# A change to a kernel

A Trainium2 kernel in raw Bass. Each change is traced through the code before it is run; then its result is given, and at the end why.

## The inputs

From the reference program:

~~~python
D_MODEL = 1024
BATCH = 1
SEQ = 256
DEPTH = 1
HEAD_DIM = 64
SB_HEADS = 8
SB_WIDTH = SB_HEADS * HEAD_DIM
RG_BLOCKS = 4
RG_BLOCK_DIM = 64
RG_WIDTH = RG_BLOCKS * RG_BLOCK_DIM
CA_HEADS = 4
CA_WIDTH = CA_HEADS * HEAD_DIM
D_MIX = SB_WIDTH + RG_WIDTH + CA_WIDTH
D_IN = 3 * SB_WIDTH + 2 * RG_WIDTH + CA_WIDTH
IN_SPLITS = (SB_WIDTH, 2 * SB_WIDTH, 3 * SB_WIDTH, 3 * SB_WIDTH + RG_WIDTH, 3 * SB_WIDTH + 2 * RG_WIDTH)
MEM_LEN = 256
CONV_WIDTH = 4
LRU_C = 8.0
SB_BLOCK = 128
N_EXPERTS = 64
TOP_K = 8
N_GROUPS = 8
TOPK_GROUPS = 4
D_EXPERT = 256
D_SHARED = 256
ROUTED_SCALE = 2.5
RMS_EPS = 1e-6
kernel_name = 'hybrid_stickbreak_rglru_memxattn_moe'
_drawn_inputs = setup_inputs
def setup_inputs(seed: int = 0) -> dict:
    key = jax.random.key(seed)
    ks = jax.random.split(key, 28)
    f = jnp.float32
    L = DEPTH
    def nrm(k, shape, fan_in):
        return jax.random.normal(k, shape, f) * fan_in ** -0.5
    def gain(k, shape):
        return 1.0 + 0.02 * jax.random.normal(k, shape, f)
    def small(k, shape):
        return 0.02 * jax.random.normal(k, shape, f)
    u = jax.random.uniform(ks[11], (L, RG_WIDTH), f, 0.9, 0.999)
    a0 = u ** (1.0 / LRU_C)
    lru_lambda = jnp.log(a0) - jnp.log1p(-a0)
    return {
        'x': jax.random.normal(ks[0], (BATCH, SEQ, D_MODEL), f),
        'mem': jax.random.normal(ks[1], (BATCH, MEM_LEN, D_MODEL), f),
        'norm_mix_g': gain(ks[2], (L, D_MODEL)),
        'norm_mem_g': gain(ks[3], (L, D_MODEL)),
        'w_in': nrm(ks[4], (L, D_MODEL, D_IN), D_MODEL),
        'conv_w': nrm(ks[5], (L, CONV_WIDTH, RG_WIDTH), CONV_WIDTH),
        'conv_b': small(ks[6], (L, RG_WIDTH)),
        'w_rgate': nrm(ks[7], (L, RG_BLOCKS, RG_BLOCK_DIM, RG_BLOCK_DIM), RG_BLOCK_DIM),
        'b_rgate': small(ks[8], (L, RG_WIDTH)),
        'w_igate': nrm(ks[9], (L, RG_BLOCKS, RG_BLOCK_DIM, RG_BLOCK_DIM), RG_BLOCK_DIM),
        'b_igate': small(ks[10], (L, RG_WIDTH)),
        'lru_lambda': lru_lambda,
        'w_mem_kv': nrm(ks[12], (L, D_MODEL, 2 * CA_WIDTH), D_MODEL),
        'q_norm_g': gain(ks[13], (L, HEAD_DIM)),
        'k_norm_g': gain(ks[14], (L, HEAD_DIM)),
        'g_out_sb': gain(ks[15], (L, SB_WIDTH)),
        'g_out_rg': gain(ks[16], (L, RG_WIDTH)),
        'g_out_ca': gain(ks[17], (L, CA_WIDTH)),
        'w_out': nrm(ks[18], (L, D_MIX, D_MODEL), D_MIX),
        'norm_ffn_g': gain(ks[19], (L, D_MODEL)),
        'w_router': nrm(ks[20], (L, D_MODEL, N_EXPERTS), D_MODEL),
        'router_bias': 0.01 * jax.random.normal(ks[21], (L, N_EXPERTS), f),
        'w_gate_e': nrm(ks[22], (L, N_EXPERTS, D_MODEL, D_EXPERT), D_MODEL),
        'w_up_e': nrm(ks[23], (L, N_EXPERTS, D_MODEL, D_EXPERT), D_MODEL),
        'w_down_e': nrm(ks[24], (L, N_EXPERTS, D_EXPERT, D_MODEL), D_EXPERT),
        'w_gate_sh': nrm(ks[25], (L, D_MODEL, D_SHARED), D_MODEL),
        'w_up_sh': nrm(ks[26], (L, D_MODEL, D_SHARED), D_MODEL),
        'w_down_sh': nrm(ks[27], (L, D_SHARED, D_MODEL), D_SHARED),
    }
def setup_inputs(seed=0):
    import zlib
    import numpy as np
    out = dict(_drawn_inputs(seed))
    spreads = {}
    factors = {'b_rgate': 3.591, 'b_igate': 2.779}
    for name, (base, spread) in spreads.items():
        noise = np.random.default_rng([zlib.crc32(name.encode()), seed]).standard_normal(out[name].shape)
        drawn = base * np.exp(spread * noise) if base else spread * noise
        out[name] = __import__('jax').numpy.asarray(drawn.astype(out[name].dtype))
    for name, factor in factors.items():
        out[name] = (out[name] * factor).astype(out[name].dtype)
    return out
~~~

## The kernel

This version passes the check below. Parts that the changes do not touch are left out, as marked.

~~~python
import concourse.bass as bass
from concourse import mybir
from contextlib import ExitStack
def hybrid_decoder_layer(
    nc: bass.Bass,
    x, mem, norm_mix_g, norm_mem_g, w_in, conv_w, conv_b, w_rgate, b_rgate, w_igate, b_igate, lru_lambda,
    w_mem_kv, q_norm_g, k_norm_g, g_out_sb, g_out_rg, g_out_ca, w_out, norm_ffn_g, w_router, router_bias,
    w_gate_e, w_up_e, w_down_e, w_gate_sh, w_up_sh, w_down_sh, out,
):
    F32, F32R, BF16, I32 = mybir.dt.float32, mybir.dt.float32r, mybir.dt.bfloat16, mybir.dt.int32
    ALU = mybir.AluOpType
    ACT = mybir.ActivationFunctionType
    AX = mybir.AxisListType
    P = 128
    _, SEQ, D = x.shape
    NT = SEQ // P
    KD = D // P
    HD = 64
    SB, RG, CA = 512, 256, 256
    SB_HEADS, CA_HEADS = SB // HD, CA // HD
    NE, GROUPS, DE = w_router.shape[2], 8, w_gate_e.shape[3]
    EG = NE // GROUPS
    KH = DE // P
    SLOTS = 64
    PAIRS = NE // 2
    EPS = 1e-6
    HUGE = 3.0e38
    SCALE = HD ** -0.5
    RING = 4
    KB = 1024
# ... lines 31 to 50 left out
    xn = at("xn", o_ring, [P, NT, D])
    memn = at("memn", o_ring + 8 * KB, [P, NT, D])
    x_in = at("x_in", o_ring + 24 * KB, [P, NT, D])
    hT = at("hT", o_ring + 48 * KB, [P, KD, SEQ])
# ... lines 55 to 57 left out
    ca_sq = at("ca_sq", o_ring + 68 * KB, [P, 2, NT, CA])
# ... lines 59 to 62 left out
    s_sg = at("s_sg", o_A + 24 * KB, [P, NT, DE])
    s_h = at("s_h", o_A + 26 * KB, [P, NT, KH, P])
# ... lines 65 to 99 left out
    x1 = at("x1", o_O, [P, NT, D])
# ... lines 101 to 104 left out
    rbias = rt("rbias", [P, NE])
    top8 = rt("top8", [P, NT, GROUPS, 8])
    gtop = rt("gtop", [P, NT, 8])
    grep = rt("grep", [P, NT, 16])
    rt = Space(o_O + 12 * KB)
    score = rt("score", [P, NT, NE])
    choice = rt("choice", [P, NT, NE])
    rt = Space(o_O + 12 * KB + 2080 + 6 * KB)
    cand = rt("cand", [P, NT, NE])
    repl = rt("repl", [P, NT, NE])
    gatew = rt("gatew", [P, NT, NE])
# ... lines 116 to 119 left out
    S = [rt(f"S{b}", [P, SEQ], F32R) for b in range(2)]
# ... lines 121 to 123 left out
    ident = r("ident", [P, P])
# ... lines 125 to 127 left out
    vecs = r("vecs", [42, P])
    vec = r("vec", [P, 42])
# ... lines 130 to 133 left out
    picked = r("picked", [P, NT, NE], BF16)
    posm = r("posm", [P, NT, NE])
    gates2 = r("gates2", [P, NT, PAIRS, 4], F32R)
    stat = r("stat", [P, 16])
# ... lines 138 to 143 left out
    grp = r("grp", [P, NT, 16])
# ... lines 145 to 147 left out
    MIX, MEM, GOUT, CW, CB, BR, BI, LAM, QN, KN = 0, 8, 16, 24, 32, 34, 36, 38, 40, 41
    with ExitStack() as ctx:
        ps = ctx.enter_context(nc.psum_tensor("ps", [P, 8, 512], F32))
        U, T, Y, ACC = 0, 1, (2, 3), (4, 5, 6, 7)
        (
            x_loaded, mem_loaded, vec_loaded, wg_loaded, wV_loaded, kv_loaded, wo_loaded, x1_loaded,
            gffn_loaded, rt_loaded, rb_loaded, consts, zeroed, ssq_act, std_act, xn_dve, vec_ps, vec_dve,
            xT_ps, xT_act, xT_dve, memT_ps, memT_act, memT_dve, unit_ps, unit_act, unit_dve, conv_dve, z_ps,
            bc_act, mask_pool, w_dve, wT_ps, wT_act, o_ps, yT_dve, lam_act, lam_dve, gelu_dve, gelu_act,
            rg_act, camax_dve, cap_dve, oca_ps, oca_dve, yrg_dve, ysq_act, wo_ps, x1_dve, x2T_ps, x2T_act,
            x2T_dve, split_act, split_dve, rt_ps, score_act, route_dve, count_ps, cum_dve, s_gu_ps,
            s_sg_act, s_h_dve, s_hT_ps, s_hT_dve, s_down_ps, pick_dve, gather_ps, xg_act, xg_dve, gu_ps,
            sg_act, h_dve, hT_ps, hTs_dve, pt_ps, S_act, gslot_dve, y_ps, yhi_act, ylo_dve, scatter_ps,
# ... lines 161 to 167 stand in the diff
            memT_ps memT_act memT_dve unit_ps unit_act unit_dve conv_dve z_ps bc_act mask_pool w_dve
            wT_ps wT_act o_ps yT_dve lam_act lam_dve gelu_dve gelu_act rg_act camax_dve cap_dve oca_ps
            oca_dve yrg_dve ysq_act wo_ps x1_dve x2T_ps x2T_act x2T_dve split_act split_dve rt_ps
            score_act route_dve count_ps cum_dve s_gu_ps s_sg_act s_h_dve s_hT_ps s_hT_dve s_down_ps
            pick_dve gather_ps xg_act xg_dve gu_ps sg_act h_dve hT_ps hTs_dve pt_ps S_act gslot_dve y_ps
# ... lines 173 to 179 stand in the diff
        gu_loaded = [ctx.enter_context(nc.semaphore(f"gu_loaded{i}")) for i in range(RING)]
        d_loaded = [ctx.enter_context(nc.semaphore(f"d_loaded{i}")) for i in range(RING)]
        block = ctx.enter_context(nc.Block())
# ... lines 183 to 199 left out
        ACT_K, DVE_K = [0, 1, 4, 5], [2, 3, 6, 7]
# ... lines 201 to 207 left out
        def load_expert(sp, n_slot, gate_src, up_src, down_src):
            sp.dma_start(ring_gu[n_slot][:, 0], gate_src.rearrange("(p k) n -> p k n", k=KD)).then_inc(gu_loaded[n_slot], 16)
            sp.dma_start(ring_gu[n_slot][:, 1], up_src.rearrange("(p k) n -> p k n", k=KD)).then_inc(gu_loaded[n_slot], 16)
            sp.dma_start(ring_d[n_slot][:], down_src.rearrange("(p k) n -> p k n", k=KH)).then_inc(d_loaded[n_slot], 16)
        @block.sync
        def _(sp):
            def cols(c, n):
                return w_in[0][:, c:c + n].rearrange("(k p) n -> p k n", p=P)
            sp.dma_start(x_in[:], x[0].rearrange("(t p) d -> p t d", p=P)).then_inc(x_loaded, 16)
# ... lines 217 to 219 left out
            for v, n in ((norm_mix_g[0], 8), (norm_mem_g[0], 8), (g_out_sb[0], 4), (g_out_rg[0], 2), (g_out_ca[0], 2),
                         (conv_w[0].rearrange("t c -> (t c)"), 8), (conv_b[0], 2), (b_rgate[0], 2), (b_igate[0], 2),
                         (lru_lambda[0], 2)):
                sp.dma_start(vecs[at_row:at_row + n, :], rows(v, n)).then_inc(vec_loaded, 16)
                at_row += n
            for i, v in enumerate((q_norm_g[0], k_norm_g[0])):
                for half in range(2):
                    sp.dma_start(vecs[QN + i:QN + i + 1, half * HD:(half + 1) * HD], rows(v, 1)).then_inc(vec_loaded, 16)
            for g in range(4):
                sp.dma_start(wA[g][:], cols(256 * g, 256)).then_inc(wA_loaded[g], 16)
            sp.dma_start(mem_in[:], mem[0].rearrange("(t p) d -> p t d", p=P)).then_inc(mem_loaded, 16)
            sp.dma_start(wV[:], cols(2 * SB, SB)).then_inc(wV_loaded, 16)
            for g in (2, 0, 1):
                if g == 0:
                    sp.dma_start(w_kv[:], w_mem_kv[0].rearrange("(k p) n -> p k n", p=P)).then_inc(kv_loaded, 16)
                sp.dma_start(wR[g][:], cols(3 * SB + 256 * g, 256)).then_inc(wR_loaded[g], 16)
            sp.wait_ge(unit_ps, 8)
            sp.dma_start(wo[:], w_out[0].rearrange("(k p) n -> p k n", p=P)).then_inc(wo_loaded, 16)
            sp.wait_ge(xT_ps, 4)
            load_expert(sp, 1, w_gate_e[0, 0], w_up_e[0, 0], w_down_e[0, 0])
            sp.wait_ge(o_ps, SB_HEADS)
            load_expert(sp, 0, w_gate_sh[0], w_up_sh[0], w_down_sh[0])
            sp.wait_ge(unit_ps, 20)
            for e in (1, 2):
                load_expert(sp, slot(e), w_gate_e[0, e], w_up_e[0, e], w_down_e[0, e])
            sp.wait_ge(s_down_ps, 1)
            load_expert(sp, slot(3), w_gate_e[0, 3], w_up_e[0, 3], w_down_e[0, 3])
            sp.wait_ge(cum_dve, 1)
            with sp.Fori(0, (NE - 4) // 4) as i:
                for half in range(2):
                    p = 2 * i + half
                    done = nc.sync.value_load(cum[0:1, bass.ds(2 * p + 2, 1)], min_val=0, max_val=NE)
                    sp.wait_ge(ov_gu_ps, 2 * done + 1)
                    sp.wait_ge(gu_ps, 2 * p + 2)
                    for side in range(2):
                        e = 4 * i + 2 * half + side + 4
                        n = slot(2 * half + side)
                        sp.dma_start(ring_gu[n][:, 0], w_gate_e[0, bass.ds(e, 1)].rearrange("o (p k) n -> p (o k) n", k=KD)).then_inc(gu_loaded[n], 16)
                        sp.dma_start(ring_gu[n][:, 1], w_up_e[0, bass.ds(e, 1)].rearrange("o (p k) n -> p (o k) n", k=KD)).then_inc(gu_loaded[n], 16)
                    sp.wait_ge(y_ps, 2 * p + 2)
                    for side in range(2):
# ... lines 261 to 270 stand in the diff
            def link(ins):
                chain[0] += 1
                ins.then_inc(pool_chain, 1)
                pool.wait_ge(pool_chain, chain[0])
# ... lines 275 to 280 stand in the diff
            link(pool.memset(ones_b[:], 1.0))
            link(pool.memset(zeros[:], 0.0))
            link(pool.memset(xpad[:, :, 0:3], 0.0))
# ... lines 284 to 289 left out
            pool.memset(grp[:], HUGE).then_inc(consts, 1)
# ... lines 291 to 295 left out
            pool.memset(stat[:, 15:16], 0.0).then_inc(zeroed, 1)
# ... lines 297 to 307 left out
            pool.dma_start(x1[:], x[0].rearrange("(t p) d -> p t d", p=P)).then_inc(x1_loaded, 16)
            pool.wait_ge(o_ps, SB_HEADS)
            pool.dma_start(w_rt[:], w_router[0].rearrange("(p k) e -> p k e", k=KD)).then_inc(rt_loaded, 16)
            pool.dma_start(rbias[:], router_bias[0].partition_broadcast(P)).then_inc(rb_loaded, 16)
            pool.wait_ge(ysq_act, 4)
            link(pool.tensor_tensor(y_sq[:, 0:2, :], y_sq[:, 0:2, :], y_sq[:, 2:4, :], ALU.add))
            pool.tensor_tensor(y_sq[:, 0, :], y_sq[:, 0, :], y_sq[:, 1, :], ALU.add).then_inc(ysum_pool, 1)
            pool.wait_ge(unit_ps, 26)
            pool.dma_start(g_ffn[:], norm_ffn_g[0].partition_broadcast(P)).then_inc(gffn_loaded, 16)
            for k in (4, 6):
                pool.wait_ge(ysq_act, k + 2)
                pool.tensor_tensor(y_sq[:, k, :], y_sq[:, k, :], y_sq[:, k + 1, :], ALU.add).then_inc(ysum_pool, 1)
            pool.wait_ge(s_gu_ps, 2)
# ... lines 321 to 324 left out
        def _(act):
            chain = [0]
            def link(ins):
                chain[0] += 1
                ins.then_inc(act_chain, 1)
                act.wait_ge(act_chain, chain[0])
            def squares(src, col, n0):
                for t in range(NT):
                    if n0 + t:
                        act.wait_ge(ssq_act, n0 + t)
                    nc.scalar.activation(ps[:, 6:8, :], src[:, t, :].rearrange("p (a b) -> p a b", a=2), ACT.Square,
                                         accum_out=stat[:, col + t:col + t + 1]).then_inc(ssq_act, 1)
# ... lines 337 to 342 stand in the diff
            for w, t in ((w_rgate, wg_r), (w_igate, wg_i)):
                wv = w[0].rearrange("(j two) c d -> two c j d", two=2)
                for half in range(2):
                    act.dma_start(t[half * HD:(half + 1) * HD], wv[half]).then_inc(wg_loaded, 16)
            act.wait_ge(vec_dve, 1)
            for k in ACT_K:
                act.wait_ge(xT_ps, k // 2 + 1)
                nc.scalar.mul(hT[:, k, :], ps[:, k // 2, k % 2 * SEQ:(k % 2 + 1) * SEQ], vec[:, MIX + k:MIX + k + 1]).then_inc(xT_act, 1)
            act.wait_ge(mem_loaded, 16)
            squares(mem_in, 4, 2)
            root(4, 4)
            act.wait_ge(lam_dve, 1)
            nc.scalar.activation(lam[:, 1, :], lam[:, 0, :], ACT.Exp).then_inc(lam_act, 1)
            def evac(n):
# ... lines 357 to 360 left out
                elif n < 10:
                    nc.scalar.copy(v_sb[:, n - 8, :], b).then_inc(unit_act, 1)
                elif n < 12:
                    nc.scalar.copy(ca_raw[:, 0, n - 10, :], b[:, 0:CA]).then_inc(unit_act, 1)
                elif n < 14:
# ... lines 366 to 371 left out
                else:
                    dst, bias = (rg_r, BR) if n == 20 else (rg_i, BI)
                    link(nc.scalar.activation(dst[:, 0, :], b[:, 0:SEQ], ACT.Sigmoid, bias=vec[:, bias:bias + 1]))
                    nc.scalar.activation(dst[:, 1, :], b[:, SEQ:2 * SEQ], ACT.Sigmoid,
                                         bias=vec[:, bias + 1:bias + 2]).then_inc(unit_act, 1)
            def evac_x2T(t):
                act.wait_ge(x2T_ps, 2 * t + 1)
                nc.scalar.copy(xn2T[:, 0:4, t * P:(t + 1) * P],
                               ps[:, 2 * t, :].rearrange("p (k q) -> p k q", k=4)).then_inc(x2T_act, 1)
            def square_and_gain(k):
                nc.scalar.activation(y_sq[:, k, :], yT[:, k, :], ACT.Square).then_inc(ysq_act, 1)
                nc.scalar.mul(yT[:, k, :], yT[:, k, :], vec[:, GOUT + k:GOUT + k + 1]).then_inc(yg_act, 1)
            for kind, n in walk:
                if kind == "unit" and owner[n] == "act":
                    evac(n)
                elif kind == "memT":
                    for k in ACT_K:
                        act.wait_ge(memT_ps, k // 2 + 1)
                        nc.scalar.mul(memT[:, k, :], ps[:, 4 + k // 2, k % 2 * SEQ:(k % 2 + 1) * SEQ],
                                      vec[:, MEM + k:MEM + k + 1]).then_inc(memT_act, 1)
                elif kind == "z":
# ... lines 393 to 396 left out
                    nc.scalar.activation(beta[n % 2][:], zb, ACT.Sigmoid, scale=SCALE).then_inc(bc_act, 1)
                    nc.scalar.activation(keep[n % 2][:], zb, ACT.Sigmoid, scale=-SCALE).then_inc(bc_act, 1)
# ... lines 399 to 401 left out
                elif kind == "ca_norm":
                    act.wait_ge(ca_ss_dve, 1)
                    nc.scalar.activation(ca_rs[:], ca_rs[:], ACT.Sqrt).then_inc(ca_rt_act, 1)
# ... lines 405 to 412 left out
            nc.scalar.activation(rg_g[:], rg_g[:], ACT.Sigmoid, scale=2.0 * 0.7978845608028654).then_inc(gelu_act, 1)
# ... lines 414 to 432 left out
            nc.scalar.activation(rg_t[:], rg_t[:], ACT.Sqrt, scale=-1.0).then_inc(rg_act, 1)
            for g in range(3):
# ... lines 435 to 439 left out
                nc.scalar.activation(g_rs[:, g, :], g_rs[:, g, :], ACT.Sqrt).then_inc(g_rt_act, 1)
            for t in range(NT):
                act.wait_ge(x1_dve, 8 + 4 * t)
                act.wait_ge(ssq_act, 4 + t)
                nc.scalar.activation(ps[:, 4 + 2 * t:6 + 2 * t, :], x1[:, t, :].rearrange("p (a b) -> p a b", a=2),
# ... lines 445 to 461 stand in the diff
            def overflow(p):
                lo = nc.scalar.value_load(cum[0:1, bass.ds(2 * p, 1)], min_val=0, max_val=NE)
                hi = nc.scalar.value_load(cum[0:1, bass.ds(2 * p + 2, 1)], min_val=0, max_val=NE)
                with nc.scalar.If(hi > lo):
                    with nc.scalar.Fori(lo, hi) as j:
# ... lines 467 to 472 left out
                        nc.scalar.activation(e_sg[:], ps[:, U, 0:DE], ACT.Silu).then_inc(ov_sg_act, 1)
# ... lines 474 to 478 left out
            def octets(it, gather_last):
                for j in range(8):
                    p, o, q, ob = 8 * it + j, 2 * it + j // 4, j % 4, j // 4
                    act.wait_ge(gu_ps, 2 * p + 2)
                    nc.scalar.activation(e_sg[:], ps[:, U, 0:DE], ACT.Silu).then_inc(sg_act, 1)
# ... lines 484 to 501 left out
        def _(dve):
            chain = [0]
            def link(ins):
                chain[0] += 1
                ins.then_inc(dve_chain, 1)
                dve.wait_ge(dve_chain, chain[0])
            def mean_eps(col, n_ssq):
                dve.wait_ge(ssq_act, n_ssq)
                nc.vector.tensor_scalar(stat[:, col + 2:col + 4], stat[:, col:col + 2], 1.0 / D, EPS, ALU.mult,
                                        ALU.add).then_inc(xn_dve, 1)
            def scale_rows(src, dst, col, n_std):
                dve.wait_ge(std_act, n_std)
                link(nc.vector.reciprocal(stat[:, col + 2:col + 4], stat[:, col + 2:col + 4]))
                for t in range(NT):
                    nc.vector.tensor_scalar(dst[:, t, :], src[:, t, :], stat[:, col + 2 + t:col + 3 + t], None,
                                            ALU.mult).then_inc(xn_dve, 1)
            mean_eps(0, 2)
            scale_rows(x_in, xn, 0, 1)
            dve.wait_ge(vec_ps, 1)
            nc.vector.tensor_copy(vec[:], ps[:, 5, 0:42]).then_inc(vec_dve, 1)
            dve.wait_ge(vec_dve, 1)
            for k in DVE_K:
                dve.wait_ge(xT_ps, k // 2 + 1)
                nc.vector.tensor_scalar(hT[:, k, :], ps[:, k // 2, k % 2 * SEQ:(k % 2 + 1) * SEQ], vec[:, MIX + k:MIX + k + 1], None,
                                        ALU.mult).then_inc(xT_dve, 1)
            mean_eps(4, 4)
            scale_rows(mem_in, memn, 4, 2)
            link(nc.vector.tensor_scalar(lam[:, 2, :], vec[:, LAM:LAM + 2], -1.0, None, ALU.mult))
            nc.vector.tensor_tensor(lam[:, 0, :], vec[:, LAM:LAM + 2], lam[:, 2, :], ALU.min).then_inc(lam_dve, 1)
            def log1p():
                dve.wait_ge(lam_act, 1)
                e = lam[:, 1, :]
                link(nc.vector.tensor_scalar(lam[:, 3, :], e, 2.0, None, ALU.add))
                link(nc.vector.reciprocal(lam[:, 3, :], lam[:, 3, :]))
# ... lines 536 to 538 left out
                link(nc.vector.tensor_scalar(lam[:, 5, :], lam[:, 4, :], 2.0 / (2 * terms + 1), 2.0 / (2 * terms - 1),
                                             ALU.mult, ALU.add))
# ... lines 541 to 547 left out
            def evac(n):
                dve.wait_ge(unit_ps, n + 1)
                b = ps[:, n % 4, :]
                if n < 8:
                    dst, src = qk[:, n, :], b[:, 0:SEQ]
                elif n < 10:
                    dst, src = v_sb[:, n - 8, :], b
                elif n < 12:
                    dst, src = ca_raw[:, 0, n - 10, :], b[:, 0:CA]
                elif n < 14:
                    link(nc.vector.tensor_copy(v_ca[:, n - 12, :], b[:, CA:2 * CA]))
                    dst, src = ca_raw[:, 1, n - 12, :], b[:, 0:CA]
                elif n < 16:
                    dst, src = xpad[:, n - 14, 3:3 + SEQ], b[:, 0:SEQ]
                elif n < 18:
                    dst, src = gate[:, n - 16, :], b[:, 0:SEQ]
                else:
                    j = n - 18
                    nc.vector.tensor_scalar(qkca[:, 2 * j:2 * j + 2, :], b.rearrange("p (c q) -> p c q", c=2),
                                            vec[:, QN + j:QN + j + 1], None, ALU.mult).then_inc(unit_dve, 1)
                    return
                nc.vector.tensor_copy(dst, src).then_inc(unit_dve, 1)
# ... lines 570 to 589 left out
            for kind, n in walk:
                if kind == "unit" and owner[n] == "dve":
                    evac(n)
                elif kind == "memT":
                    for k in DVE_K:
                        dve.wait_ge(memT_ps, k // 2 + 1)
                        nc.vector.tensor_scalar(memT[:, k, :], ps[:, 4 + k // 2, k % 2 * SEQ:(k % 2 + 1) * SEQ],
                                                vec[:, MEM + k:MEM + k + 1], None, ALU.mult).then_inc(memT_dve, 1)
                elif kind == "z":
# ... lines 599 to 603 left out
                    nc.vector.tensor_tensor_scan(rs[:, 0:P][:, ::-1], kp[:, 0:P][:, ::-1], zeros[:, 0:P], 1.0,
                                                 ALU.mult, ALU.add).then_inc(dve_chain, 1)
                    nc.vector.tensor_tensor_scan(rs[:, P + 1:NZ + 1][:, ::-1], kp[:, P:NZ][:, ::-1], zeros[:], 1.0,
                                                 ALU.mult, ALU.add).then_inc(dve_chain, 1)
                    chain[0] += 2
                    dve.wait_ge(dve_chain, chain[0])
# ... lines 610 to 623 left out
                elif kind == "ca_square":
# ... lines 625 to 629 left out
                    nc.vector.tensor_scalar(ca_rs[:], ca_rs[:], 1.0 / HD, EPS, ALU.mult, ALU.add).then_inc(ca_ss_dve, 1)
                elif kind == "ca_norm":
                    dve.wait_ge(ca_rt_act, 1)
                    link(nc.vector.reciprocal(ca_rs[:], ca_rs[:]))
                    heads = ca_raw[:].rearrange("p a t (h d) -> p (a t h) d", d=HD)
                    nc.vector.tensor_tensor(heads, heads, ca_rs[:].rearrange("p a t h -> p (a t h)").unsqueeze(2)
                                            .to_broadcast([P, 2 * NT * CA_HEADS, HD]), ALU.mult).then_inc(ca_rs_dve, 1)
# ... lines 637 to 658 left out
            def mean_square(g, width):
                dve.wait_ge(unit_ps, SUMS[g] + 1)
                nc.vector.tensor_scalar(g_rs[:, g, :], ps[:, SUMS[g] % 4, 0:NT], 1.0 / width, EPS, ALU.mult,
                                        ALU.add).then_inc(unit_dve, 1)
            def residual(u):
                g, t, half = projections[u]
                if t == 0 and half == 0:
                    dve.wait_ge(g_rt_act, g + 1)
                    link(nc.vector.reciprocal(g_rs[:, g, :], g_rs[:, g, :]))
                dve.wait_ge(wo_ps, u + 1)
                if g:
                    dve.wait_ge(x1_dve, projections.index((g - 1, t, half)) + 1)
                c = slice(half * 512, (half + 1) * 512)
                nc.vector.scalar_tensor_tensor(x1[:, t, c], ps[:, ACC[2 * t + half], :], g_rs[:, g, t:t + 1], x1[:, t, c],
                                               ALU.mult, ALU.add).then_inc(x1_dve, 1)
# ... lines 674 to 677 left out
            nc.vector.scalar_tensor_tensor(rg_t[:], rg_u[:], 1.0, rg_t[:], ALU.add, ALU.mult).then_inc(rg_dve, 1)
# ... lines 679 to 698 left out
            for u in range(3):
                residual(u)
            ca_result(1)
            residual(3)
            mean_square(1, RG)
            residual(4)
# ... lines 705 to 768 stand in the diff
            dve.wait_ge(s_hT_ps, 1)
            nc.vector.tensor_copy(s_hT[:], ps[:, 2, :].rearrange("p (k t) -> p k t", k=KH)).then_inc(s_hT_dve, 1)
            def build_pick(o, buf):
                for t in range(NT):
                    nc.vector.tensor_tensor(
                        pick[buf][:, t, :].rearrange("p (e s) -> p e s", s=SLOTS),
                        iota1[:, 0:SLOTS].unsqueeze(1).to_broadcast([P, 8, SLOTS]),
                        posm[:, t, bass.ds(8 * o, 8)].unsqueeze(2).to_broadcast([P, 8, SLOTS]),
                        ALU.is_equal).then_inc(pick_dve, 1)
            build_pick(0, 0)
            cr = cnt_row
            link(nc.vector.tensor_scalar(cr[:, 1, 0:NE], ps[0:1, 3, 2 * NE:3 * NE], float(SLOTS), None, ALU.is_gt))
            link(nc.vector.tensor_scalar(cr[:, 2, 0:NE], ps[0:1, 3, 2 * NE:3 * NE], float(SLOTS + P), None, ALU.is_gt))
            link(nc.vector.tensor_tensor(cr[:, 1, 0:NE], cr[:, 1, 0:NE], cr[:, 2, 0:NE], ALU.add))
            link(nc.vector.tensor_tensor_scan(cr[:, 0, 1:NE + 1], cr[:, 1, 0:NE], cr[:, 3, 0:NE], 0.0, ALU.add, ALU.add))
            nc.vector.tensor_copy(cum[:], cr[:, 0, :]).then_inc(cum_dve, 1)
# ... lines 785 to 790 stand in the diff
            dve.wait_ge(cum_dve, 1)
            def slot_gates(dst, sem, sides=(0, 1)):
                for part, side in enumerate(sides):
                    rws = slice(part * SLOTS, (part + 1) * SLOTS)
                    nc.vector.reduce_sum(dst[rws], ps[rws, T, SEQ + side:SEQ + side + 3:2], AX.X).then_inc(sem, 1)
            def hidden(dst, sem):
                nc.vector.tensor_tensor(dst[:].rearrange("q k p -> q p k"), e_sg[:].rearrange("q (p k) -> q p k", k=KH),
                                        ps[:, U, DE:2 * DE].rearrange("q (p k) -> q p k", k=KH), ALU.mult).then_inc(sem, 1)
            def hidden_T(sem):
                nc.vector.tensor_copy(e_hT[:], ps[:, U, 0:2 * P].rearrange("p (k t) -> p k t", k=KH)).then_inc(sem, 1)
            def overflow(p):
                c0 = nc.vector.value_load(cum[0:1, bass.ds(2 * p, 1)], min_val=0, max_val=NE)
# ... lines 803 to 809 left out
            def overflow_item(e, side, j, c):
# ... lines 811 to 814 left out
                for t in range(NT):
                    nc.vector.tensor_tensor(ov_pick[:, t, :], iota1[:, bass.ds(first, P)],
                                            posm[:, t, bass.ds(e, 1)].to_broadcast([P, P]),
                                            ALU.is_equal).then_inc(ov_pick_dve, 1)
# ... lines 819 to 827 left out
                for half in range(2):
                    dve.wait_ge(ov_yhi_act, 2 * j + half + 1)
                    c = slice(half * 512, (half + 1) * 512)
                    nc.vector.scalar_tensor_tensor(ylo[:, c], ps[:, Y[half], :], ov_gslot[:], yhi[:, c].bitcast(F32),
                                                   ALU.mult, ALU.subtract).then_inc(ov_ylo_dve, 1)
            def octets(it, gather_last):
                for j in range(8):
# ... lines 835 to 850 left out
                    for half in range(2):
                        dve.wait_ge(yhi_act, 2 * p + half + 2)
                        c = slice(half * 512, (half + 1) * 512)
                        nc.vector.scalar_tensor_tensor(ylo[:, c], ps[:, Y[half], :], gslot[:, j % 2:j % 2 + 1],
                                                       yhi[:, c].bitcast(F32), ALU.mult, ALU.subtract).then_inc(ylo_dve, 1)
# ... lines 856 to 860 left out
            for t in range(NT):
                for half in range(2):
                    dve.wait_ge(last_ps, 2 * t + half + 1)
                    c = slice(half * 512, (half + 1) * 512)
                    nc.vector.tensor_tensor(x1[:, t, c], x1[:, t, c], ps[:, ACC[2 * t + half], :], ALU.add).then_inc(out_dve, 1)
# ... lines 866 to 872 stand in the diff
                for k in range(KD):
                    for t in range(NT):
                        c = (k % 2) * SEQ + t * P
                        last = nc.tensor.transpose(ps[:, b0 + k // 2, c:c + P], src(t, k), ident[:])
                    if k % 2:
# ... lines 878 to 888 stand in the diff
                        pe.wait_ge(wA_loaded[n // 2], 16)
                        w, c = wA[n // 2], n % 2 * P
                    else:
                        g, c = rg_cols[n]
# ... lines 893 to 898 stand in the diff
                        (8, hT, wV, SB, wV_loaded) if n < 10 else
                        (10, hT, wR[2], CA, wR_loaded[2]) if n < 12 else (12, memT, w_kv, 2 * CA, kv_loaded))
                    pe.wait_ge(loaded, 16)
# ... lines 902 to 907 left out
                elif n < 20:
                    pe.wait_ge(ca_rs_dve, 1)
# ... lines 910 to 929 left out
                elif n in SUMS:
                    g = SUMS.index(n)
                    pe.wait_ge(ysum_pool, g + 1)
# ... lines 933 to 989 left out
            def project(u):
# ... lines 991 to 993 left out
                if g:
                    pe.wait_ge(x1_dve, projections.index((g - 1, t, half)) + 1)
                chunks = ((0, 1, 2, 3), (4, 5), (6, 7))[g]
                for k in chunks:
                    if t == 0 and half == 0:
                        pe.wait_ge(yg_act, k + 1)
# ... lines 1000 to 1019 left out
            project(5)
            unit(34)
# ... lines 1022 to 1058 stand in the diff
            for t in range(NT):
                for half in range(2):
                    for kk in range(KH):
                        last = mm(ps[:, ACC[2 * t + half], :], s_hT[:, kk, t * P:(t + 1) * P],
                                  ring_d[0][:, kk, half * 512:(half + 1) * 512], start=kk == 0, stop=False,
# ... lines 1064 to 1092 left out
            def down(na, nb, sem):
                for half in range(2):
                    for kk in range(KH):
                        for side, n in enumerate((na, nb)):
                            last = mm(ps[side * SLOTS:(side + 1) * SLOTS, Y[half], :],
                                      e_hT[:, kk, side * SLOTS:(side + 1) * SLOTS],
                                      ring_d[n][:, kk, half * 512:(half + 1) * 512], start=kk == 0, stop=kk == KH - 1)
                    last.then_inc(sem, 1)
            def scatter(to_token, hi, lo, sem, final=False):
# ... lines 1102 to 1107 left out
                        if final:
                            last.then_inc(sem, 1)
                if not final:
# ... lines 1111 to 1116 stand in the diff
                                  ov_pick[:, t, :].bitcast(F32), start=t == 0, stop=t == NT - 1)
                    if k % 4 == 3:
                        last.then_inc(ov_gather_ps, 1)
                slots_T(lambda t: ov_pick[:, t, :], lambda t: gates2[:, t, bass.ds(p, 1), :], ov_pt_ps)
# ... lines 1121 to 1133 left out
            def octets(it, gather_last):
                for j in range(8):
# ... lines 1136 to 1141 left out
                    pe.wait_ge(gu_loaded[na], 32 * fills(it, 2 * j))
                    pe.wait_ge(gu_loaded[nb], 32 * fills(it, 2 * j + 1))
# ... lines 1144 to 1154 left out
                    c2 = nc.tensor.value_load(cum[0:1, bass.ds(2 * p + 2, 1)], min_val=0, max_val=NE)
                    with nc.tensor.If(c2 > c0):
                        c1 = nc.tensor.value_load(cum[0:1, bass.ds(2 * p + 1, 1)], min_val=0, max_val=NE)
# ... lines 1158 to 1161 left out
                    if more:
                        if q == 0:
                            pe.wait_ge(pick_dve, 2 * (o + 2))
                        gather_chunk(2 * q, 1 - ob, Y[0])
# ... lines 1166 to 1171 stand in the diff
                    pe.wait_ge(hTs_dve, p + 2)
                    if more:
                        pe.wait_ge(xg_act, 4 * (o + 1) + q + 1)
# ... lines 1175 to 1204 left out
~~~

## The check

Each version is built for the chip and then run in the instruction-level simulator with its race detector on. The run must end, and the outputs must be finite and agree with the reference within bounds. A version can fail by a data race, a semaphore race, a deadlock, NaN or inf, wrong values, a read of memory that it has not written, or a refusal by the build. The simulator fills memory that was never written with NaN and refuses most reads of bytes that still belong to an earlier tile.

## Change 1, to the kernel above

~~~diff
--- before.py
+++ after.py
@@ -161,7 +161,7 @@
             ov_pick_dve, ov_gather_ps, ov_xg_act, ov_xg_dve, ov_pt_ps, ov_S_act, ov_gslot_dve, ov_gu_ps,
             ov_sg_act, ov_h_dve, ov_hT_ps, ov_hTs_dve, ov_y_ps, ov_yhi_act, ov_ylo_dve, ov_scatter_ps,
             last_ps, out_dve, stored, act_chain, dve_chain, pool_chain, rg_dve, ca_ss_dve, ca_rt_act,
-            ca_rs_dve, yg_act, ysum_pool, g_rt_act,
+            ca_rs_dve, gates_dve, yg_act, ysum_pool, g_rt_act,
         ) = [ctx.enter_context(nc.semaphore(name)) for name in """
             x_loaded mem_loaded vec_loaded wg_loaded wV_loaded kv_loaded wo_loaded x1_loaded gffn_loaded
             rt_loaded rb_loaded consts zeroed ssq_act std_act xn_dve vec_ps vec_dve xT_ps xT_act xT_dve
@@ -173,7 +173,7 @@
             yhi_act ylo_dve scatter_ps ov_pick_dve ov_gather_ps ov_xg_act ov_xg_dve ov_pt_ps ov_S_act
             ov_gslot_dve ov_gu_ps ov_sg_act ov_h_dve ov_hT_ps ov_hTs_dve ov_y_ps ov_yhi_act ov_ylo_dve
             ov_scatter_ps last_ps out_dve stored act_chain dve_chain pool_chain rg_dve ca_ss_dve
-            ca_rt_act ca_rs_dve yg_act ysum_pool g_rt_act
+            ca_rt_act ca_rs_dve gates_dve yg_act ysum_pool g_rt_act
         """.split()]
         wA_loaded = [ctx.enter_context(nc.semaphore(f"wA_loaded{g}")) for g in range(4)]
         wR_loaded = [ctx.enter_context(nc.semaphore(f"wR_loaded{g}")) for g in range(3)]
@@ -261,10 +261,12 @@
                         e = 4 * i + 2 * half + side + 4
                         n = slot(2 * half + side)
                         sp.dma_start(ring_d[n][:], w_down_e[0, bass.ds(e, 1)].rearrange("o (p k) n -> p (o k) n", k=KH)).then_inc(d_loaded[n], 16)
-            for c in range(NT):
-                sp.wait_ge(out_dve, 2 * c + 2)
-                sp.dma_start(out[0, c * P:(c + 1) * P, :], x1[:, c, :]).then_inc(stored, 16)
-            sp.wait_ge(stored, 16 * NT)
+            for t in range(NT):
+                for half in range(2):
+                    sp.wait_ge(out_dve, 2 * t + half + 1)
+                    c = slice(half * 512, (half + 1) * 512)
+                    sp.dma_start(out[0, t * P:(t + 1) * P, c], x1[:, t, c]).then_inc(stored, 16)
+            sp.wait_ge(stored, 16 * 2 * NT)
         @block.gpsimd
         def _(pool):
             chain = [0]
@@ -275,6 +277,7 @@
             def diagonal(t, value_off, cmp, lo, n):
                 return pool.affine_select(out=t, in_=t, compare_op=cmp, fill=value_off, base=lo, pattern=[[-1, n]],
                                           channel_multiplier=1)
+            pool.memset(stat[:, 14:15], 0.0).then_inc(consts, 1)
             link(pool.memset(ident[:], 0.0))
             diagonal(ident[:], 1.0, ALU.not_equal, 0, P).then_inc(consts, 1)
             link(pool.memset(ones[:], 1.0))
@@ -337,6 +340,9 @@
             def root(col, n):
                 act.wait_ge(xn_dve, n)
                 nc.scalar.activation(stat[:, col + 2:col + 4], stat[:, col + 2:col + 4], ACT.Sqrt).then_inc(std_act, 1)
+            act.wait_ge(consts, 1)
+            nc.scalar.activation(stat[:, 14:15], stat[:, 14:15], ACT.Sqrt).then_inc(act_chain, 1)
+            chain[0] += 1
             act.wait_ge(x_loaded, 16)
             squares(x_in, 0, 0)
             root(0, 1)
@@ -445,17 +451,14 @@
                                      ACT.Square, accum_out=stat[:, t:t + 1]).then_inc(ssq_act, 1)
                 act.wait_ge(xn_dve, 7 + 2 * t)
                 nc.scalar.activation(stat[:, 2 + t:3 + t], stat[:, 2 + t:3 + t], ACT.Sqrt).then_inc(std_act, 1)
-                if t == 1:
-                    evac_x2T(0)
-            evac_x2T(1)
+                evac_x2T(t)
+            for t in range(NT):
+                act.wait_ge(rt_ps, t + 1)
+                nc.scalar.activation(score[:, t, :], ps[:, 4 + t, 0:NE], ACT.Sigmoid).then_inc(score_act, 1)
+                act.wait_ge(s_gu_ps, t + 1)
+                nc.scalar.activation(s_sg[:, t, :], ps[:, t, 0:DE], ACT.Silu).then_inc(s_sg_act, 1)
             for t in range(NT):
                 nc.scalar.copy(xhi[:, t], xn2[:, t]).then_inc(split_act, 1)
-            act.wait_ge(rt_ps, 2)
-            for t in range(NT):
-                nc.scalar.activation(score[:, t, :], ps[:, 4 + t, 0:NE], ACT.Sigmoid).then_inc(score_act, 1)
-            for t in range(NT):
-                act.wait_ge(s_gu_ps, t + 1)
-                nc.scalar.activation(s_sg[:, t, :], ps[:, t, 0:DE], ACT.Silu).then_inc(s_sg_act, 1)
             for i in range(KD // 2):
                 act.wait_ge(gather_ps, 2 * i + 1)
                 nc.scalar.copy(xg[0][:, 2 * i, :], ps[:, Y[0], :]).then_inc(xg_act, 1)
@@ -705,64 +708,60 @@
             mean_square(2, CA)
             for u in range(5, 8):
                 residual(u)
-            for t in range(NT):
-                if t == 1:
-                    residual(10)
-                    residual(11)
+            def second_norm(t):
                 dve.wait_ge(ssq_act, 5 + t)
                 rms = stat[:, 2 + t:3 + t]
                 nc.vector.tensor_scalar(rms, stat[:, t:t + 1], 1.0 / D, EPS, ALU.mult, ALU.add).then_inc(xn_dve, 1)
                 dve.wait_ge(std_act, 3 + t)
                 link(nc.vector.reciprocal(rms, rms))
-                if t == 0:
-                    dve.wait_ge(gffn_loaded, 16)
+                dve.wait_ge(gffn_loaded, 16)
                 nc.vector.scalar_tensor_tensor(xn2[:, t], x1[:, t, :].rearrange("q (p k) -> q k p", k=KD), rms,
                                                g_ffn[:].rearrange("q (p k) -> q k p", k=KD), ALU.mult,
                                                ALU.mult).then_inc(xn_dve, 1)
-                if t == 0:
-                    residual(8)
-                    residual(9)
-            for t in range(NT):
+            def evac_x2T(t):
                 dve.wait_ge(x2T_ps, 2 * t + 2)
                 nc.vector.tensor_copy(xn2T[:, 4:8, t * P:(t + 1) * P],
                                       ps[:, 2 * t + 1, :].rearrange("p (k q) -> p k q", k=4)).then_inc(x2T_dve, 1)
-            dve.wait_ge(score_act, 2)
-            dve.wait_ge(rb_loaded, 16)
-            dve.wait_ge(consts, 2)
-            link(nc.vector.tensor_tensor(choice[:], score[:], rbias[:].unsqueeze(1).to_broadcast([P, NT, NE]), ALU.add))
-            for t in range(NT):
+            def route(t):
+                dve.wait_ge(score_act, t + 1)
+                link(nc.vector.tensor_tensor(choice[:, t, :], score[:, t, :], rbias[:], ALU.add))
                 for g in range(GROUPS):
-                    link(nc.vector.max(top8[:, t, g, :], choice[:, t, g * EG:(g + 1) * EG]))
-            for t in range(NT):
+                    nc.vector.max(top8[:, t, g, :], choice[:, t, g * EG:(g + 1) * EG]).then_inc(dve_chain, 1)
+                chain[0] += GROUPS
+                dve.wait_ge(dve_chain, chain[0])
                 link(nc.vector.tensor_tensor(grp[:, t, 0:GROUPS], top8[:, t, :, 0], top8[:, t, :, 1], ALU.add))
                 link(nc.vector.memset(grp[:, t, 12:16], -HUGE))
                 link(nc.vector.max(gtop[:, t, :], grp[:, t, :]))
                 link(nc.vector.match_replace(grep[:, t, :], gtop[:, t, :], grp[:, t, :], -HUGE))
                 link(nc.vector.tensor_tensor(grep[:, t, 0:GROUPS], grep[:, t, 0:GROUPS], grp[:, t, 0:GROUPS], ALU.is_equal))
-                m = grep[:, t, 0:GROUPS].unsqueeze(2).to_broadcast([P, GROUPS, EG])
-                cg = cand[:, t, :].rearrange("p (g e) -> p g e", g=GROUPS)
                 link(nc.vector.tensor_scalar(grp[:, t, 0:GROUPS], grep[:, t, 0:GROUPS], -1.0, 1.0, ALU.mult, ALU.add))
                 link(nc.vector.tensor_scalar(grep[:, t, 0:GROUPS], grep[:, t, 0:GROUPS], -HUGE, None, ALU.mult))
-                m1 = grp[:, t, 0:GROUPS].unsqueeze(2).to_broadcast([P, GROUPS, EG])
-                link(nc.vector.tensor_tensor(cg, choice[:, t, :].rearrange("p (g e) -> p g e", g=GROUPS), m1, ALU.mult))
-                link(nc.vector.tensor_tensor(cg, cg, m, ALU.add))
+                cg = cand[:, t, :].rearrange("p (g e) -> p g e", g=GROUPS)
+                taken = grp[:, t, 0:GROUPS].unsqueeze(2).to_broadcast([P, GROUPS, EG])
+                off = grep[:, t, 0:GROUPS].unsqueeze(2).to_broadcast([P, GROUPS, EG])
+                link(nc.vector.tensor_tensor(cg, choice[:, t, :].rearrange("p (g e) -> p g e", g=GROUPS), taken, ALU.mult))
+                link(nc.vector.tensor_tensor(cg, cg, off, ALU.add))
                 link(nc.vector.max(gtop[:, t, :], cand[:, t, :]))
                 link(nc.vector.match_replace(repl[:, t, :], gtop[:, t, :], cand[:, t, :], HUGE))
-            link(nc.vector.tensor_scalar(repl[:], repl[:], HUGE, None, ALU.is_equal))
-            nc.vector.tensor_copy(picked[:], repl[:]).then_inc(route_dve, 1)
-            link(nc.vector.tensor_tensor(gatew[:], repl[:], score[:], ALU.mult))
-            link(nc.vector.reduce_sum(stat[:, 4:6], gatew[:], AX.X))
-            link(nc.vector.tensor_scalar(stat[:, 4:6], stat[:, 4:6], 1e-20, None, ALU.add))
-            link(nc.vector.reciprocal(stat[:, 4:6], stat[:, 4:6]))
-            for t in range(NT):
-                link(nc.vector.tensor_scalar(gatew[:, t, :], gatew[:, t, :], stat[:, 4 + t:5 + t], 2.5, ALU.mult, ALU.mult))
-            g4 = gatew[:].rearrange("p t (n two) -> p t n two", two=2)
-            link(nc.vector.tensor_copy(gates2[:, :, :, 0:2], g4))
-            link(nc.vector.tensor_tensor(gates2[:, :, :, 2:4], g4, gates2[:, :, :, 0:2].bitcast(F32), ALU.subtract))
-            for t in range(NT):
+                link(nc.vector.tensor_scalar(repl[:, t, :], repl[:, t, :], HUGE, None, ALU.is_equal))
+                nc.vector.tensor_copy(picked[:, t, :], repl[:, t, :]).then_inc(route_dve, 1)
+            def shared_hidden(t):
                 dve.wait_ge(s_sg_act, t + 1)
                 nc.vector.tensor_tensor(s_h[:, t].rearrange("q k p -> q p k"), s_sg[:, t, :].rearrange("q (p k) -> q p k", k=KH),
                                         ps[:, t, DE:2 * DE].rearrange("q (p k) -> q p k", k=KH), ALU.mult).then_inc(s_h_dve, 1)
+            second_norm(0)
+            residual(8)
+            residual(9)
+            evac_x2T(0)
+            residual(10)
+            residual(11)
+            second_norm(1)
+            dve.wait_ge(rb_loaded, 16)
+            dve.wait_ge(consts, 3)
+            evac_x2T(1)
+            for t in range(NT):
+                route(t)
+                shared_hidden(t)
             dve.wait_ge(count_ps, 1)
             link(nc.vector.scalar_tensor_tensor(posm[:], ps[:, 3, 0:NT * NE].rearrange("p (t e) -> p t e", t=NT), 1.0,
                                                 repl[:], ALU.add, ALU.mult))
@@ -785,6 +784,16 @@
             for t in range(NT):
                 dve.wait_ge(split_act, t + 1)
                 nc.vector.tensor_tensor(xlo[:, t], xn2[:, t], xhi[:, t].bitcast(F32), ALU.subtract).then_inc(split_dve, 1)
+            link(nc.vector.tensor_tensor(gatew[:], repl[:], score[:], ALU.mult))
+            link(nc.vector.reduce_sum(stat[:, 4:6], gatew[:], AX.X))
+            link(nc.vector.tensor_scalar(stat[:, 4:6], stat[:, 4:6], 1e-20, None, ALU.add))
+            link(nc.vector.reciprocal(stat[:, 4:6], stat[:, 4:6]))
+            for t in range(NT):
+                link(nc.vector.tensor_scalar(gatew[:, t, :], gatew[:, t, :], stat[:, 4 + t:5 + t], 2.5, ALU.mult, ALU.mult))
+            g4 = gatew[:].rearrange("p t (n two) -> p t n two", two=2)
+            link(nc.vector.tensor_copy(gates2[:, :, :, 0:2], g4))
+            nc.vector.tensor_tensor(gates2[:, :, :, 2:4], g4, gates2[:, :, :, 0:2].bitcast(F32),
+                                    ALU.subtract).then_inc(gates_dve, 1)
             for i in range(KD // 2):
                 dve.wait_ge(gather_ps, 2 * i + 2)
                 nc.vector.tensor_copy(xg[0][:, 2 * i + 1, :], ps[:, Y[1], :]).then_inc(xg_dve, 1)
@@ -866,7 +875,7 @@
         @block.tensor
         def _(pe):
             mm = nc.tensor.matmul
-            pe.wait_ge(consts, 1)
+            pe.wait_ge(consts, 2)
             pe.wait_ge(vec_loaded, 16 * 14)
             nc.tensor.transpose(ps[:, 5, 0:42], vecs[:], ident[0:42, 0:42]).then_inc(vec_ps, 1)
             def transposes(src, b0, sem):
@@ -878,11 +887,12 @@
                         last.then_inc(sem, 1)
             pe.wait_ge(xn_dve, 3)
             transposes(lambda t, k: xn[:, t, k * P:(k + 1) * P], 0, xT_ps)
-            pe.wait_ge(xT_act, KD // 2)
-            pe.wait_ge(xT_dve, KD // 2)
             def unit(n):
                 if n >= 4:
                     freed(pe, n - 4)
+                elif n == 1:
+                    pe.wait_ge(xT_act, KD // 2)
+                    pe.wait_ge(xT_dve, KD // 2)
                 b = ps[:, n % 4, :]
                 if n < 8 or 14 <= n < 18:
                     if n < 8:
@@ -893,6 +903,11 @@
                         pe.wait_ge(wR_loaded[g], 16)
                         w = wR[g]
                     for k in range(KD):
+                        if n == 0:
+                            if k in ACT_K:
+                                pe.wait_ge(xT_act, ACT_K.index(k) + 1)
+                            else:
+                                pe.wait_ge(xT_dve, DVE_K.index(k) + 1)
                         last = mm(b[:, 0:SEQ], w[:, k, c:c + P], hT[:, k, :], start=k == 0, stop=k == KD - 1)
                 elif n < 14:
                     first, act_T, w, out_n, loaded = (
@@ -1022,37 +1037,46 @@
             for u in range(6, 12):
                 project(u)
             pe.wait_ge(rt_loaded, 16)
-            for t in range(NT):
+            def transpose_xn2(t):
                 pe.wait_ge(xn_dve, 8 + 2 * t)
                 for k in range(KD):
                     last = nc.tensor.transpose(ps[:, 2 * t + k // 4, k % 4 * P:(k % 4 + 1) * P], xn2[:, t, k, :], ident[:])
                     if k % 4 == 3:
                         last.then_inc(x2T_ps, 1)
+            def router(t):
                 pe.wait_ge(x2T_act, t + 1)
                 pe.wait_ge(x2T_dve, t + 1)
                 for k in range(KD):
                     last = mm(ps[:, 4 + t, 0:NE], xn2T[:, k, t * P:(t + 1) * P], w_rt[:, k, :],
                               start=k == 0, stop=k == KD - 1)
                 last.then_inc(rt_ps, 1)
-            pe.wait_ge(gu_loaded[0], 32)
-            for t in range(NT):
+            def shared_gate_up(t):
                 for k in range(KD):
                     last = mm(ps[:, t, :], xn2T[:, k, t * P:(t + 1) * P], ring_gu[0][:, :, k, :],
                               start=k == 0, stop=k == KD - 1)
                 last.then_inc(s_gu_ps, 1)
-            pe.wait_ge(route_dve, 1)
+            def shared_transpose(t):
+                pe.wait_ge(s_h_dve, t + 1)
+                for kk in range(KH):
+                    c = kk * SEQ + t * P
+                    last = nc.tensor.transpose(ps[:, 2, c:c + P], s_h[:, t, kk, :], ident[:])
+                return last
+            transpose_xn2(0)
+            router(0)
+            transpose_xn2(1)
+            pe.wait_ge(gu_loaded[0], 32)
+            shared_gate_up(0)
+            router(1)
+            shared_gate_up(1)
+            shared_transpose(0)
+            pe.wait_ge(route_dve, 2)
             pb = ps[:, 3, :]
             mm(pb[:, 0:NE], upper[:], picked[:, 0, :], start=True, stop=True)
             mm(pb[:, NE:2 * NE], upper[:], picked[:, 1, :], start=True, stop=False)
             mm(pb[:, NE:2 * NE], ones_b[:], picked[:, 0, :], start=False, stop=True)
             mm(pb[:, 2 * NE:3 * NE], ones_b[:], picked[:, 0, :], start=True, stop=False)
             mm(pb[:, 2 * NE:3 * NE], ones_b[:], picked[:, 1, :], start=False, stop=True).then_inc(count_ps, 1)
-            pe.wait_ge(s_h_dve, 2)
-            for t in range(NT):
-                for kk in range(KH):
-                    c = kk * SEQ + t * P
-                    last = nc.tensor.transpose(ps[:, 2, c:c + P], s_h[:, t, kk, :], ident[:])
-            last.then_inc(s_hT_ps, 1)
+            shared_transpose(1).then_inc(s_hT_ps, 1)
             pe.wait_ge(d_loaded[0], 16)
             pe.wait_ge(s_hT_dve, 1)
             pe.wait_ge(score_act, 2)
@@ -1111,6 +1135,7 @@
                     last.then_inc(sem, 1)
             def overflow_item(p, j, n, d_fill):
                 pe.wait_ge(ov_pick_dve, 2 * j + 2)
+                pe.wait_ge(gates_dve, 1)
                 for k in range(KD):
                     for t in range(NT):
                         last = mm(ps[:, Y[k // 4], k % 4 * P:(k % 4 + 1) * P], xn2[:, t, k, :],
@@ -1166,6 +1191,8 @@
                         gather_chunk(2 * q + 1, 1 - ob, Y[1])
                     pe.wait_ge(h_dve, p + 1)
                     hidden_T(e_h, hT_ps)
+                    if j == 0:
+                        pe.wait_ge(gates_dve, 1)
                     slots_T(lambda t: pick[ob][:, t, c:c + 2 * SLOTS], lambda t: gates2[:, t, bass.ds(p, 1), :], pt_ps)
                     pe.wait_ge(d_loaded[na], 16 * fills(it, 2 * j))
                     pe.wait_ge(d_loaded[nb], 16 * fills(it, 2 * j + 1))
~~~

### Trace

1. Hunks in diff order.
- Semaphore list: adds `gates_dve`.
- Sync tail: four half-row stores of `x1`, waits on `out_dve`, `stored` to 64.
- GpSimd: new `memset(stat[:, 14:15])` that increments `consts`.
- ScalarE head: a Sqrt on `stat[:, 14:15]`, `act_chain`, `chain[0] += 1`.
- ScalarE second norm: `evac_x2T(t)` per trip; `score` and `s_sg` interleaved per t; `xhi` copies moved later.
- VectorE: split into `second_norm`, `evac_x2T`, `route`, `shared_hidden`; `route_dve` counts twice; `consts` wait 3.
- VectorE: `gatew`/`gates2` block moved later, ends on `gates_dve`.
- TensorE: `consts` wait 2.
- TensorE: `xT_act`/`xT_dve` waits move into `unit` (n == 1 whole, n == 0 per k).
- TensorE: new order of transposes, router, shared gate/up; banks 0 to 5.
- TensorE: two waits on `gates_dve`.

2. `consts`. Increments on GpSimd: `stat` memset (1), `ident` diagonal (2), `grp` memset (3). Waits are ScalarE 1, TensorE 2, VectorE 3, each old value plus one. Can another increment meet a wait? `link(pool.memset(ident[:], 0.0))` stands between the first two, and further links stand between the second and third. Lines 284 to 289 and 291 to 295 are left out and may hold another wait on `consts`.

3. Warm-up Sqrt. The memset writes column 14 and `act.wait_ge(consts, 1)` precedes the read; sqrt(0) = 0. `chain[0] += 1` keeps later links at the right count. No printed line touches column 14 again.

4. Stores. `out_dve` reaches 2t+half+1 = 1, 2, 3, 4 after the add that writes `x1[:, t, c]`; each store reads that slice only. Four DMAs give 4 × 16 = 64 = `16 * 2 * NT`, and only the full count is awaited.

5. Unit 0. The transposes put chunk k in bank k // 2, columns (k % 2)·256 onward. ScalarE evacuates k = 0, 1, 4, 5 (banks 0, 2), VectorE k = 2, 3, 6, 7 (banks 1, 3). The two removed waits held all TensorE work until both counts reached 4.
- n = 0: `b = ps[:, 0, :]`, output `b[:, 0:SEQ]`, bank 0, columns 0 to 255, all 128 partitions.
- k = 0: `pe.wait_ge(xT_act, 1)`, met when the mul that read `ps[:, 0, 0:256]` is complete. The matmul then writes those same columns, so the same-byte hazard is ordered.
- ScalarE's next instruction, k = 1, reads `ps[:, 0, 256:512]`, bank 0, behind `xT_ps >= 1` only, which is already met. It increments `xT_act` to 2.
- Does anything hold the k = 0 matmul until `xT_act` is 2? The printed waits before it are `wA_loaded[0]` and `xT_act >= 1`. The wait for 2 comes only before the k = 1 matmul. In the other direction, ScalarE waits on no TensorE count between `xT_ps` and its k = 1 evacuation.
- k = 2, 3 wait `xT_dve` 1, 2; k = 4, 5 wait `xT_act` 3, 4; k = 6, 7 wait `xT_dve` 3, 4. Each `hT[:, k, :]` read is covered.
The Trainium skill, "PSUM — Partial Sum Buffer", states that two engines on one bank and quadrant at once collide even at disjoint columns, and that guarding goes by bank, not by address. The TensorE write at k = 0 and the ScalarE read at k = 1 share bank 0 in all four quadrants and are unordered. Lines 183 to 207, which build `walk`, are left out; the new n == 0 waits place unit 0 right after the transposes.

6. Unit 1 writes bank 1 behind `xT_act >= 4` and `xT_dve >= 4`, so banks 1 to 3 are free by then.

7. Deadlock in the new order? ScalarE at t = 0: `x1_dve >= 8` (residual 7), `xn_dve >= 7`, Sqrt, then `x2T_ps >= 1`. TensorE reaches `transpose_xn2(0)` only after `project(6..11)`; each needs `x1_dve` from group g − 1, whose units precede them in the list. Lines 991 to 993 and the list `projections` are left out. With the counts 8 and 12 of `8 + 4 * t`, tile 0 is complete at unit 7 and tile 1 at unit 11, and projections 8 to 11 need residuals no later than 9 only if 10 and 11 follow 8 and 9. VectorE runs `second_norm(0)`, `residual(8)`, `residual(9)` before it blocks on `x2T_ps >= 2`, so `x1_dve` reaches 10 and TensorE can finish `project(11)`. Residuals 10 and 11 follow; ScalarE's t = 1 wait for 12 is met after its `evac_x2T(0)`. The printed lines form no cycle.

8. Banks 4 to 7. `router(0)` writes bank 4, behind `x2T_act >= 1`, which ScalarE increments after its t = 0 Square into banks 4 and 5. The t = 1 Square writes banks 6 and 7 after `x1_dve >= 12`. `router(1)` writes bank 5 behind `x2T_act >= 2`. The `score` read of bank 4 + t waits `rt_ps >= t + 1`, while TensorE works in banks 2, 3, 0 and 5.

9. Banks 0 to 3. `shared_gate_up(0)` writes bank 0, last read by ScalarE's `evac_x2T(0)`; `router(0)` waited for it. `shared_gate_up(1)` writes bank 1 after `x2T_dve >= 2`. `shared_transpose(0)` writes bank 2 after `x2T_act >= 2`; the count matmuls write bank 3 after `x2T_dve >= 2`. `shared_hidden(t)` reads bank t only after `s_sg_act >= t + 1`, so ScalarE has left it.

10. `route(t)`. The eight `max` instructions write disjoint `top8` slices, read a linked `choice`, and `dve_chain` is awaited at +8. The final copy reads a linked `repl`. `route_dve` reaches 2 after both `picked` halves, matching `pe.wait_ge(route_dve, 2)`. `rbias[:]` is [128, 64], as is `score[:, t, :]`. Whether `repl`, `cand` or `gatew` alias other live tiles depends on offsets that are left out.

11. Moved `xhi` copies: ScalarE has passed `rt_ps >= 2`, which follows `xn_dve >= 10` through TensorE, so `xn2` is written. `xlo` waits `split_act`.

12. `gates2`. Its readers through `slots_T` wait `gates_dve >= 1` at j == 0 and in `overflow_item`. VectorE increments it before its `gather_ps` waits, so no cycle arises. The moved block reads `repl` and `score`, both covered by earlier links and `score_act` waits.

13. Weighing. The counts balance and the reordering closes on printed waits. The one open item is step 5: the first matmul of unit 0 writes bank 0 while ScalarE's second evacuation may still read the other half of it. No semaphore orders the pair on any schedule, and it is met in the first phase, before every other changed region. The doubt is whether the detector works by bank or by byte; by byte the pair is disjoint. The forecast is a PSUM bank conflict reported as a data race.

Verdict before the run: it fails with a data race (chance of passing: 20 in 100).

### Result

The version failed with a data race.

~~~text
PsumBankConflict: PSUM bank conflict (core 0): PE WRITE(ps) and the earlier Activation READ(ps) both use PSUM bank 0, partitions 0-31, and nothing orders them: the earlier instruction is Activation instruction #10 and engine PE is only synchronized with Activation instructions through #9.
Prior Instruction I-461 : ACT Activation wait:S[xT_ps]>=1 out=[dt.float32@hT_60_set+256:[[2048, 128], [1, 256]]] in=[dt.float32@ps_set+256:[[4096, 128], [1, 256]], 0, dt.float32@vec_141_set+1:[[42, 128], [1, 1]], 0] func=ActivationFunctionType.Identity  update:S[xT_act]++1
Current Instruction I-4855 :  PE Matmult wait:S[xT_act]>=1 out=[dt.float32@ps_set:[[4096, 128], [1, 256]]] in=[dt.float32@hT_60_set:[[2048, 128], [1, 256]], dt.float32@wA0_66_set:[[2048, 128], [1, 128]]] start_tensor_calc=True stop_tensor_calc=False tile_size=(128, 128) tile_position=(0, 0) 
~~~

## Trying a fix

Step 5 found this: the PE WRITE in bank 0 is unit 0's k = 0 matmul behind `xT_act` >= 1, and Activation #10 is the k = 1 evacuation, while PE is synchronized through #9. A repair can count both ScalarE reads of bank 0 before the first matmul.

~~~diff
--- before.py
+++ after.py
@@ -906,5 +906,5 @@
                         if n == 0:
                             if k in ACT_K:
-                                pe.wait_ge(xT_act, ACT_K.index(k) + 1)
+                                pe.wait_ge(xT_act, max(ACT_K.index(k) + 1, 2))
                             else:
                                 pe.wait_ge(xT_dve, DVE_K.index(k) + 1)
~~~

At k = 0 the wait becomes `xT_act >= 2`, after both ScalarE reads of bank 0; the later evacuations read banks 1 to 3, which unit 0 never writes. ScalarE needs nothing from unit 0 for that count, so no cycle arises. The main risk is a hidden fault: the delayed `gatew` block may meet overlapping tiles whose offsets are left out. The printed bank reuse in the reordered tail is guarded, so passing is more likely than not. Chance of passing: 77 in 100.

The patched version passed the check.

The run confirms that counting both ScalarE reads of bank 0 closes the fault; the patched version was not run on a chip. The patch cures it and adds only the order that bank 0 needs. It gives up the overlap of the k = 0 matmul with ScalarE's k = 1 evacuation. A `pe.wait_ge(xT_act, 2)` ahead of unit 0's k loop would also do. The hunks of the reordered tail were not tested alone.

## Why change 1 failed

The deciding rule is in the Trainium skill, "PSUM — Partial Sum Buffer": two engines on one bank and quadrant at once collide even at disjoint columns. Before the change, `pe.wait_ge(xT_act, KD // 2)` and `pe.wait_ge(xT_dve, KD // 2)` stood ahead of every unit.

By that page, when the two overlap on a chip they raise `PSUM_COLLISION`, and a colliding read mostly returns wrong data, here into `hT` (not run).

The trace in hindsight. Step 5 decided it. The result settles step 13's doubt: for two engines in one PSUM bank the detector does not go by byte, since it reports disjoint columns of one bank.

False:
- Step 2, "each old value plus one": true for TensorE (1 to 2) and VectorE (2 to 3); ScalarE's `act.wait_ge(consts, 1)` is new.
- Step 13, "before every other changed region": the new `stat[:, 14:15]` memset and Sqrt come earlier.
- Step 8, "banks 2, 3, 0 and 5": the list omits bank 1, which `shared_gate_up(1)` writes, and bank 5 belongs in it only for t = 0, since the t = 1 read is itself of bank 5 and waits for `router(1)`. The step's conclusion stands.

Step 5 inferred the place of unit 0 without `walk`; the message bears out its wait. Step 7 guessed the order of `projections`, and steps 2 and 10 rested on left-out lines. The patched version keeps that code and passes, which closes those doubts in the simulator only. The trace named no second fault, and the run showed none.

To carry over. When one coarse wait before a matmul is split into per-chunk waits, list every earlier access by another engine to the matmul's output PSUM bank in the 32-partition quadrants that it writes, other columns included, and check that the waits before the first matmul cover all of them.
